# A change to a kernel

A Trainium2 kernel in raw Bass. Each change is traced through the code before it is run; then its result is given, and at the end why.

## The inputs

From the reference program:

~~~python
D_MODEL = 1024
BATCH = 1
SEQ = 256
DEPTH = 2
N_A = DEPTH // 2
N_B = DEPTH - N_A
HEAD_DIM = 64
CHUNK = 128
N_SG = 12
SG_WIDTH = N_SG * HEAD_DIM
DIL_PAIRS = ((128, 1), (512, 4), (2048, 16))
HEADS_PER_DIL = 4
N_DIL_HEADS = HEADS_PER_DIL * len(DIL_PAIRS)
DIL_Q_WIDTH = N_DIL_HEADS * HEAD_DIM
DIL_OUT_WIDTH = HEADS_PER_DIL * HEAD_DIM
N_MEM = 256
MEM_HEADS = 4
MEM_WIDTH = MEM_HEADS * HEAD_DIM
N_EXPERTS = 16
N_EXPERT_GROUPS = 4
EXPERTS_PER_GROUP = N_EXPERTS // N_EXPERT_GROUPS
TOP_K = 2
D_EXPERT = 1024
MOE_BLOCK = 128
ALPHA = (2 * DEPTH) ** 0.25
BETA = (8 * DEPTH) ** -0.25
LN_EPS = 1e-5
ATT_SCALE = 1.0 / math.sqrt(HEAD_DIM)
RET_HEADS = 8
RET_DK = 64
RET_DV = 128
RET_CHUNK = 128
RET_THETA = 10000.0
DSA_HEADS = 8
DSA_DIM = 64
ROT_DIM = DSA_DIM // 4
ROPE_THETA = 500000.0
IDX_HEADS = 4
IDX_DIM = 64
TOPK_MAX = 256
Q_BLOCK = 128
RWKV_HEADS = 8
RWKV_DIM = 64
DECAY_LORA = 64
AAA_LORA = 64
GATE_LORA = 128
RWKV_GN_EPS = 64e-5
D_FF = 2816
RMS_EPS = 1e-6
def setup_inputs(seed=0):
    out = dict(first_inputs(seed))
    for name, value in second_inputs(seed + 1).items():
        if name != "x":
            out[name + "_2"] = value
    return out
def setup_inputs(seed=0):
    import zlib
    import numpy as np
    out = dict(_drawn_inputs(seed))
    spreads = {}
    factors = {'sg_ln_g': 7.659,
     'sg_ln_b': 3.231,
     'norm_ffa_2': 2.7,
     'rwkv_w2_2': 8.0,
     'rwkv_a0_2': 2.848,
     'rwkv_k_k_2': 26.378,
     'rwkv_k_a_2': 5.21,
     'rwkv_ln_w_2': 16.819,
     'rwkv_ln_b_2': 23.986,
     'norm_ffb_2': 4.198,
     'norm_final_2': 22.842}
    for name, (base, spread) in spreads.items():
        noise = np.random.default_rng([zlib.crc32(name.encode()), seed]).standard_normal(out[name].shape)
        drawn = base * np.exp(spread * noise) if base else spread * noise
        out[name] = __import__('jax').numpy.asarray(drawn.astype(out[name].dtype))
    for name, factor in factors.items():
        out[name] = (out[name] * factor).astype(out[name].dtype)
    return out
~~~

## The kernel

This version passes the check below. Parts that the changes do not touch are left out, as marked.

~~~python
from contextlib import ExitStack
import math
import numpy as np
import concourse.bass as bass
from concourse import mybir
F32 = mybir.dt.float32
F32R = mybir.dt.float32r
I32 = mybir.dt.int32
ALU = mybir.AluOpType
ACT = mybir.ActivationFunctionType
AX = mybir.AxisListType
P = 128
D = 1024
KC = D // P
SEQ = 256
T = SEQ // P
LAYERS = 2
# ... lines 18 to 20 left out
DIL_HEADS, DIL_OUT = 12, 4
# ... lines 22 to 24 left out
EXPERTS, GROUPS = 16, 4
CAP = 64
# ... lines 27 to 37 left out
SCALE = 1.0 / math.sqrt(HD)
NEG = -1e30
PAD_LOW = -3e38
MARK = 3e38
# ... lines 42 to 46 left out
BANKS = 4
# ... lines 48 to 77 left out
def constants():
    f = np.float32
    i = np.arange(P)
    s, t = i[:, None], i[None, :]
    one = {}
    one["ident"] = np.eye(P, dtype=f)
# ... lines 84 to 90 stand in the diff
    one["reldist"] = (k - q).astype(f).reshape(P, -1)
    for d in DILATIONS:
        ok = (k <= q) & ((q - k) % d == 0) & ((q - k) // d <= DIL_WINDOW)
        one[f"dil{d}"] = np.where(ok, 0.0, NEG).astype(f).reshape(P, -1)
# ... lines 95 to 114 left out
    two["decay"] = dec.astype(f).reshape(P, -1)
    two["causal"] = np.where(k <= q, 0.0, NEG).astype(f).reshape(P, -1)
    for name, rot, theta in (("ret", HD, 10000.0), ("rot", ROT, 500000.0)):
        inv = (f(theta) ** (-np.arange(0, rot, 2, dtype=f) / f(rot))).astype(f)
        ang = (np.arange(SEQ, dtype=f)[:, None] * inv[None, :]).astype(f)
# ... lines 120 to 125 stand in the diff
        for name, v in part.items():
            at[name] = (n, n + v.shape[1])
            n += v.shape[1]
            cols.append(np.ascontiguousarray(v, f))
        out.append((at, np.ascontiguousarray(np.concatenate(cols, 1))))
    return out
class Counter:
    def __init__(self, semaphore, step=1, start=0):
        self.semaphore, self.step, self.n, self.base = semaphore, step, start, 0
    def value(self, n):
        v = n * self.step
        return v if isinstance(self.base, int) and self.base == 0 else self.base + v
    def next(self, k=1):
        self.n += k
        return self.value(self.n)
    def peek(self):
        return self.value(self.n + 1)
class Ring:
    def __init__(self, size):
        self.size, self.n, self.rounds = size, 0, 0
    def take(self):
        place, turn = self.n % self.size, self.n // self.size
        self.n += 1
        return place, turn
    def value(self, turn, step=1):
        v = turn * step
        return v if isinstance(self.rounds, int) and self.rounds == 0 else self.rounds * step + v
def build(nc, a, out, regions=("A", "moe0", "B", "moe1", "two"), layers_two=LAYERS):
    (c1_at, _), (c2_at, _) = constants()
    NC = max(max(v[1] for v in c1_at.values()), max(v[1] for v in c2_at.values()))
    with ExitStack() as ctx:
        def sb(name, shape, dt=F32):
            return ctx.enter_context(nc.sbuf_tensor(name, shape, dt))
        def sem(name):
            return ctx.enter_context(nc.semaphore(name))
# ... lines 161 to 166 left out
        X = sb("x_tok", [P, T, D])
        XT, XH = sb_twice("x_chan", [P, KC, SEQ])
        H, H_parts = sb_twice("h_tok", [P, T, D])
        GB = sb("norm_gain_bias", [P, 2, D])
        C = sb("tables", [P, NC + 512])
        ARENA = 21760
        W, W_parts = sb_twice("arena", [P, ARENA])
        ps = ctx.enter_context(nc.psum_tensor("psum", [P, 8, 512], F32))
# ... lines 175 to 192 left out
        def tab(at, name, *shape):
            lo, hi = at[name]
            v = C[:, lo:hi]
            if shape:
                v = v.rearrange("p (a b) -> p a b", b=shape[-1])
            return v
        ident = tab(c1_at, "ident")
        def stage_semaphores(tag, slots):
            return ([sem(f"piece_full{b}{tag}") for b in range(BANKS)],
# ... lines 202 to 208 stand in the diff
        s_full, s_free, s_slot, s_acc_full, s_acc_free, s_used, s_v2p, s_a2p, s_v2a, s_a2v = SEMS["A"]
        def use(semaphores):
            nonlocal s_full, s_free, s_slot, s_acc_full, s_acc_free, s_used, s_v2p, s_a2p, s_v2a, s_a2v
            s_full, s_free, s_slot, s_acc_full, s_acc_free, s_used, s_v2p, s_a2p, s_v2a, s_a2v = semaphores
        s_aj = sem("sum_job_used")
        s_result = sem("result_in_x")
        s_nb = sem("passes_known")
        s_hi, s_split = sem("high_parts"), sem("weights_split")
        s_gates = sem("gates_full")
        s_half = sem("expert_rows_used")
        s_x, s_root_known = sem("tokens_ready"), sem("token_roots")
        s_exp = sem("sparse_exponentials")
# ... lines 221 to 230 stand in the diff
            def __init__(self, eng, name):
                self.e, self.name = eng, name
# ... lines 233 to 293 left out
            def high(self, in_h=False):
# ... lines 295 to 297 left out
                before = self.in_high.get(buf)
                self.in_high[buf] = self.jobs.n
                return buf, before
            def skip(self, k=1):
                self.pieces.n += k
            def take(self):
                return self.pieces.take()[0]
            def filled(self):
                return self.pieces.value((self.pieces.n - 1) // BANKS + 1)
            def emptied(self):
                return self.pieces.value((self.pieces.n - 1) // BANKS + 1)
            def read_out(self, n):
                return self.pieces.value(n // BANKS + 2)
# ... lines 311 to 318 left out
            def mm(self, *args, **kw):
                return nc.tensor.matmul(*args, **kw)
# ... lines 321 to 360 left out
        class Stream(Engine):
            before = None
# ... lines 363 to 376 left out
            def load(self, src, n, width):
                s, r = self.jobs.take()
                self.wait_slot(() if self.before is None else (s,))
                self.e.dma_start(ring[:, s, :n * width].rearrange("p (k n) -> p k n", n=width),
                                 src.rearrange("(k p) n -> p k n", p=P)).then_inc(s_slot[s], 16)
# ... lines 382 to 395 left out
        class Relay(Engine):
            def freed(self, jobs=1, pieces=1):
                for _ in range(pieces):
                    b, r = self.pieces.take()
                self.e.wait_ge(s_full[b], self.pieces.value(r + 1))
                self.jobs.n += jobs
                self.e.sem_inc(s_used, jobs)
            def pad(self):
# ... lines 404 to 406 left out
                if k:
                    b, r = (self.pieces.n - 1) % BANKS, (self.pieces.n - 1) // BANKS
                    self.e.wait_ge(s_full[b], self.pieces.value(r + 1))
                    self.jobs.n += k
                    self.e.sem_inc(s_used, k)
        class Lanes(Engine):
            def other_jobs(self, k):
                self.jobs.n += k
            def sync(self):
                self.e.drain()
            def pad(self, owner=False):
                while self.pieces.n % BANKS:
                    if owner:
                        b = self.take()
                        self.e.wait_ge(s_full[b], self.filled())
                        self.e.nop().then_inc(s_free[b], 1)
                    else:
# ... lines 424 to 436 stand in the diff
            elif len(shape) == 3:
                r = r.rearrange("p (a b c) -> p a b c", b=shape[1], c=shape[2])
            return r
# ... lines 440 to 446 left out
        CAT_L, X_L, MEM_H, MEM_L = (view(lo, KC, SEQ, of=W_parts) for lo in (3584, 5632, 0, 7680))
# ... lines 448 to 453 left out
        XG, PM, PG, PGT = lay(KC, P), lay(T, P), lay(T, P), lay(SEQ)
# ... lines 455 to 469 left out
        LSUM, MX, NMX, RCP = (tiny(DIL_HEADS, T) for _ in range(4))
        ST, MVAR, RSTD = tiny(T, 12, 6)[:, :, 0:4, :], tiny(T, 2), tiny(T)
        EPS, LNEPS, READY = tiny(1), tiny(1), tiny(1)
        SGB = tiny(N_SG)
        NORMS = (("ln1_g", 0), ("ln1_b", 0), ("ln1_g", 1), ("ln1_b", 1), ("ln2_g", 0), ("ln2_b", 0))
        NORM_COLS = tiny(len(NORMS) * KC)
        NORM_ROWS = sb("norm_rows", [len(NORMS) * KC, P])
# ... lines 477 to 485 stand in the diff
        LSE, LW = tiny(DIL_HEADS, T), tiny(DIL_HEADS, T)
        LM, LS4 = tiny(DIL_OUT, T), tiny(DIL_OUT, T)
        NPASS = sb("n_passes", [1, 1], I32)
        ones_t = tab(c1_at, "ones")
# ... lines 490 to 497 left out
        def flat(x):
            return x.rearrange("p a b -> p (a b)")
# ... lines 500 to 503 left out
        pe, v, s, g, sp = (Tensor(nc.tensor, "pe"), Lanes(nc.vector, "v"), Lanes(nc.scalar, "s"),
                           Relay(nc.gpsimd, "g"), Stream(nc.sync, "sp"))
# ... lines 506 to 508 left out
        def copy_channels(en, mine, dst, n_chunks, gain=None, bias=None):
            for i, c in enumerate(range(0, n_chunks, 2)):
# ... lines 511 to 516 left out
                for j in range(m):
                    src, o = ps[:, b, j * SEQ:(j + 1) * SEQ], dst[:, c + j, :]
                    if gain is not None:
# ... lines 520 to 522 left out
                        else:
                            last = nc.scalar.activation(o, src, ACT.Identity, scale=gain[:, c + j:c + j + 1],
                                                        bias=bias[:, c + j:c + j + 1])
                    elif mine:
                        last = nc.vector.tensor_copy(o, src)
# ... lines 528 to 537 stand in the diff
                        pe.e.wait_ge(s_free[b], pe.pieces.value((entry + i) // BANKS + 1))
                    for j in range(2):
                        c = 2 * i + j
                        last = nc.tensor.transpose(ps[:, b, j * SEQ + t * P:j * SEQ + (t + 1) * P],
                                                   src[:, t, c * P:(c + 1) * P], ident)
                    if t == T - 1:
                        last.then_inc(s_full[b], 1)
            return entry
        def chunk_ready(entry, k):
            if k % 2 == 0:
                pe.e.wait_ge(s_free[(entry + k // 2) % BANKS], pe.read_out(entry + k // 2))
        def pe_scores(heads, q, k, first_inc=None):
            for h in heads:
                b = pe.take()
                pe.e.wait_ge(s_free[b], pe.emptied())
# ... lines 553 to 558 left out
        def v_scores(heads, probs, bias=None, settle=True):
# ... lines 560 to 578 left out
            elif settle:
                for n in range(v.pieces.n - len(heads), v.pieces.n):
                    v.e.wait_ge(s_free[(n) % BANKS], v.read_out(n))
        def s_scores(heads, probs, bias=False):
            for h in heads:
                if bias:
# ... lines 585 to 587 left out
                    for t in range(T):
                        last = nc.scalar.activation(probs[:, h, t, :], BUF["scores"][:, i, t, :], ACT.Exp,
                                                    bias=NMX[:, h, t:t + 1], accum_out=LSUM[:, h, t:t + 1])
                    last.then_inc(s_a2v, 1)
                else:
# ... lines 593 to 595 left out
                    for t in range(T):
                        last = nc.scalar.activation(probs[:, h, t, :], ps[:, b, t * SEQ:(t + 1) * SEQ], ACT.Exp,
                                                    bias=NMX[:, h, t:t + 1], scale=SCALE,
# ... lines 599 to 607 left out
        def pe_values(heads, probs, val, out_head, first, final, bank0=4):
# ... lines 609 to 614 left out
            def values(h, i, n):
# ... lines 616 to 639 left out
        def v_norm(buf, n, eps, gain=None, bias=None):
# ... lines 641 to 678 left out
        def v_gain_and_bias(loads):
            v.e.wait_ge(s_load["gb"], 16 * loads)
            v.sync()
            for t in range(T):
                nc.vector.tensor_tensor(X[:, t, :], X[:, t, :], GB[:, 0, :], ALU.mult)
            v.sync()
            for t in range(T):
                nc.vector.tensor_tensor(X[:, t, :], X[:, t, :], GB[:, 1, :], ALU.add)
        def s_load_gb(gain, bias, n, wait=True):
# ... lines 688 to 738 left out
        def v_add_experts(l, between=None):
# ... lines 740 to 764 left out
        def pe_a():
# ... lines 766 to 768 left out
            mem, x = (MEM_H, MEM_L), (XH, X_L)
# ... lines 770 to 775 left out
            pe.e.wait_ge(s_free[done % BANKS], pe.read_out(done))
            for i in range(2 * SG // BLK):
# ... lines 778 to 782 left out
                if i == 1:
                    pe.e.wait_ge(s_load["sgw"], 32)
                    for i4 in range(2):
                        pe.transposes([(j * P, SGW[:, i4 * 4 + j, :], P, P) for j in range(4)])
                if i == 2:
                    pe.transposes([(j * P, SGW[:, 8 + j, :], P, P) for j in range(4)])
                    pe.e.wait_ge(s_load["norms"], 16 * len(NORMS))
# ... lines 790 to 793 left out
            pe.e.wait_ge(s_v2p, pe.c["v2p"].next())
            for i in range(3):
                b = pe.take()
                pe.e.wait_ge(s_free[b], pe.emptied())
# ... lines 798 to 802 left out
            pe.e.wait_ge(s_free[(q_piece) % BANKS], pe.read_out(q_piece))
# ... lines 804 to 806 left out
            pe.e.wait_ge(s_v2p, pe.c["v2p"].next())
            pe.to_channels(UG, 6)
            for n in range(3):
                pe.e.wait_ge(s_free[(pe.pieces.n - 1 - n) % BANKS], pe.read_out(pe.pieces.n - 1 - n))
            pe.e.wait_ge(s_acc_free, pe.c["accf"].peek())
# ... lines 812 to 814 left out
            for n in (pe.pieces.n - 2, pe.pieces.n - 1):
                pe.e.wait_ge(s_free[n % BANKS], pe.read_out(n))
# ... lines 817 to 825 stand in the diff
            copy_piece(s, MK[0])
            s_high(XH, None, 6)
# ... lines 828 to 844 left out
            s_part_high()
            s.skip(3)
# ... lines 847 to 852 stand in the diff
            s_root_table()
            s_part_high()
            s.skip(5)
        def v_a():
# ... lines 857 to 869 left out
            v.e.wait_ge(s_load["tables1"], 16)
# ... lines 871 to 889 left out
            v.e.wait_ge(s_load["gb"], 32)
# ... lines 891 to 910 left out
            nc.vector.nop().then_inc(s_v2p, 1)
# ... lines 912 to 916 left out
            nc.vector.tensor_tensor(CAT_L[:, 6:8, :], mem_out, f32(CAT_H[:, 6:8, :]), ALU.subtract).then_inc(s_acc_free, 1)
# ... lines 918 to 938 left out
        def sp_a():
            sp.blocks(a["w_mem_k"][0], 0, MEM_W)
            sp.e.wait_ge(s_load["mem"], 16)
            sp.blocks(a["w_mem_v"][0], 0, MEM_W)
            sp.blocks(a["w_in_a"], 0, (RAW - 2) * BLK)
            sp.e.dma_start(C[:, P:a["tables1"].shape[1]], a["tables1"][:, P:]).then_inc(s_load["tables1"], 16)
# ... lines 945 to 951 stand in the diff
            sp.blocks(a["w_in_a"], (RAW - 2) * BLK, 2 * SG + MEM_W)
            sp.blocks(a["w_mem_k"][1], 0, MEM_W)
# ... lines 954 to 958 left out
        def pe_score_pair(p, q, k):
            banks = []
            for _ in range(2):
                banks.append(pe.take())
                pe.e.wait_ge(s_free[banks[-1]], pe.emptied())
# ... lines 964 to 974 left out
        def pe_value_pair(p, turned, out, val, probs):
            for n in turned:
                pe.e.wait_ge(s_free[n % BANKS], pe.read_out(n))
# ... lines 978 to 981 left out
        def pe_b():
            pe.stage("B")
            entry = pe_turn_tokens(X)
# ... lines 985 to 990 left out
            pe.e.wait_ge(s_free[q_piece % BANKS], pe.read_out(q_piece))
# ... lines 992 to 1001 left out
            def values(p, turned):
# ... lines 1003 to 1055 left out
        def s_b():
# ... lines 1057 to 1060 left out
            gain, bias = norm_col("ln2_g", 0), norm_col("ln2_b", 0)
            for c in range(0, KC, 2):
                b = s.take()
                s.e.wait_ge(s_full[b], s.filled())
                for j in range(2):
                    last = nc.scalar.activation(XH[:, c + j, :], ps[:, b, j * SEQ:(j + 1) * SEQ], ACT.Identity,
                                                scale=gain[:, c + j:c + j + 1], bias=bias[:, c + j:c + j + 1])
# ... lines 1068 to 1125 left out
        def v_b():
# ... lines 1127 to 1241 left out
            nc.vector.tensor_tensor(flat(B_CAT_L[:, 2:4, :]), ps[:, 7, :], flat(f32(CAT_H[:, 2:4, :])),
                                    ALU.subtract).then_inc(s_acc_free, 1)
# ... lines 1244 to 1282 left out
            return {2: (None if l == 0 else 5, 4), 3: (2, 3)}.get(j, (None, None))
        def spare_loaded(l, i):
# ... lines 1285 to 1316 stand in the diff
                opened = [pe.take() for _ in range(2)]
                for b in opened:
                    pe.e.wait_ge(s_free[b], pe.emptied())
                return opened
            def step(j, opened, act, spares=(None, None)):
                rows = []
                for spare in spares:
# ... lines 1324 to 1327 left out
                    else:
                        pe.e.wait_ge(s_spare[spare], spare_loaded(l, spare))
# ... lines 1330 to 1341 left out
            def half_step(half, opened):
                rows = []
                for e in range(2):
                    slot = pe.job()
                    pe.e.wait_ge(s_slot[slot], pe.landed())
                    rows.append(COLUMN_ROWS[slot])
                for kk in range(2):
                    for e in range(2):
# ... lines 1350 to 1367 stand in the diff
                read(gathered[0])
                gate = two_pieces()
                step(0, gate, XG)
                return gate, gathered[1]
            def rest(begun, first=False):
                gate, second_half = begun
                up = two_pieces()
                step(0, up, XG)
                for j in range(1, 4):
                    if j == 2:
                        read(second_half)
                    step(j, gate, XG, (0, 1) if first and j == 3 else (None, None))
                    step(j, up, XG)
            def down(last=False, first=False):
                up_piece = pe.pieces.n - 2
                pe.e.wait_ge(s_v2p, pe.c["v2p"].next())
# ... lines 1384 to 1415 left out
                gate = begin(gathered)
                read_turned()
                for half in range(2):
                    read(down_piece + half)
# ... lines 1420 to 1432 stand in the diff
                    rest(down())
            loops(pe, l, later_pairs(pe), body)
            down(last=True)
        def s_moe(l):
            s.stage(f"moe{l}")
            s_stds()
            copy_channels(s, 0, XT, KC, norm_col("ln1_g", l), norm_col("ln1_b", l))
            s.e.wait_ge(s_v2a, s.c["v2a"].next())
            nc.scalar.activation(flat(PR), flat(LG), ACT.Exp).then_inc(s_a2v, 1)
            if l == 0:
                s_load_rows()
            s.skip(2)
            def evict(dst):
                b = s.take()
                s.e.wait_ge(s_full[b], s.filled())
                nc.scalar.activation(dst, ps[:, b, 0:dst.shape[1]], ACT.Copy).then_inc(s_free[b], 1)
            def pair(last):
# ... lines 1450 to 1459 left out
                for t in range(T):
                    evict(PGT[:, t * P:(t + 1) * P])
                evict(YD[:, 0:512])
                if last:
# ... lines 1464 to 1470 stand in the diff
            s_load_gb(a["ln2_g"][l], a["ln2_b"][l], D, wait=False)
# ... lines 1472 to 1476 left out
        def v_moe(l):
# ... lines 1478 to 1482 left out
            v_hat(1)
# ... lines 1484 to 1493 stand in the diff
            v.sync()
            def over_experts(x):
                return x.unsqueeze(2).broadcast_to([P, T, EXPERTS])
            nc.vector.tensor_tensor(LG[:, :, :], logits, over_experts(MX[:, 0, :]), ALU.subtract).then_inc(s_v2a, 1)
            v.sync()
            nc.vector.nop().then_inc(s_free[b], 1)
            v.e.wait_ge(s_a2v, v.c["a2v"].next())
            nc.vector.tensor_reduce(LSUM[:, 0, :], PR[:, :, :], AX.X, ALU.add)
# ... lines 1502 to 1511 stand in the diff
            nc.vector.tensor_tensor(TOP2[:, :, :], of[:, :, 0:2], of[:, :, 2:4], ALU.max)
# ... lines 1513 to 1518 left out
            v.sync()
# ... lines 1520 to 1566 stand in the diff
                cols = bass.ds(pr * 2, 2)
                nc.vector.tensor_copy(POS2[:, :, :], PSEL[:, :, cols])
                nc.vector.tensor_copy(GT2[:, :, :], GATES[:, :, cols])
                v.sync()
                nc.vector.tensor_scalar(PSEL[:, :, cols], POS2[:, :, :], -float(CAP), None, ALU.add)
                for t in range(T):
                    for e in range(2):
                        last = nc.vector.tensor_scalar(PM[:, t, e * CAP:(e + 1) * CAP], iota, POS2[:, t, e:e + 1],
                                                       None, ALU.is_equal)
                return last
# ... lines 1577 to 1582 left out
            def evict(dst):
                b = v.take()
                v.e.wait_ge(s_full[b], v.filled())
                nc.vector.tensor_copy(dst, ps[:, b, :]).then_inc(s_free[b], 1)
            def pair(i, last):
# ... lines 1588 to 1590 left out
                else:
                    gates_in_places()
                    v.sync()
                    places(later_pair(v, i + 1)).then_inc(s_v2p, 1)
                v.skip(2)
                for half in range(2):
# ... lines 1597 to 1599 left out
                    v.e.wait_ge(s_free[gate % BANKS], v.read_out(gate))
# ... lines 1601 to 1604 left out
                if not last:
                    evict(flat(XG[:, 4:8, :]))
                v.skip(T + 1)
                if last:
# ... lines 1609 to 1615 stand in the diff
            nc.vector.tensor_reduce(CNT[:, 4:5], CNT[:, 1:SEQ // CAP], AX.X, ALU.add)
# ... lines 1617 to 1623 stand in the diff
                    pair(i * 2 + (1 + k), False)
            loops(v, l, later_pairs(v), body)
            pair(PAIRS - 1, True)
        def g_moe(l):
            g.stage(f"moe{l}")
            g.skip(6 + 2)
            def steps_done(n, ring_jobs=2):
                for _ in range(n):
                    g.e.wait_ge(s_half, g.c["half"].next())
                    g.jobs.n += ring_jobs
                    if ring_jobs:
# ... lines 1635 to 1660 left out
        def sp_moe(l):
            sp.stage(f"moe{l}")
            used, old = sp.before
            def rows_of_expert(w, e, j, pr):
                src = a[w][l, bass.ds(pr * 2 + e, 1), j * 2 * P:(j + 1) * 2 * P, :]
                sp.e.lower_val(src.offset * 4)
                return src.rearrange("o (p k) n -> p (o k) n", p=P)
            def one(w, e, j, pr):
                sl, r = sp.jobs.take()
                src = rows_of_expert(w, e, j, pr)
                sp.wait_slot()
                sp.e.dma_start(EXPERT_ROWS[sl], src).then_inc(s_slot[sl], 16)
# ... lines 1673 to 1681 left out
            def spare(i, w, e, j):
                sp.e.dma_start(spare_rows(l)[i], rows_of_expert(w, e, j, 0)).then_inc(s_spare[i], 16)
            def spare_half(i, half, w, e, j):
                src = rows_of_expert(w, e, j, 0)[:, :, half * 512:(half + 1) * 512]
                sp.e.dma_start(spare_rows(l)[i][half], src).then_inc(s_spare[i], 16)
# ... lines 1687 to 1708 left out
            else:
# ... lines 1710 to 1714 left out
                sp.e.wait_ge(SEMS["B"][3], 1)
                first_turns(SLOTS + 1)
                sp.e.wait_ge(SEMS["B"][3], 2)
# ... lines 1718 to 1720 left out
            spare(0, "w_gate", 0, 3)
            spare(1, "w_gate", 1, 3)
            if l == 0:
# ... lines 1724 to 1737 stand in the diff
                sp.enter(f"moe{l}", (i, 1))
                for k in range(2):
# ... lines 1740 to 1743 left out
            for half in range(2):
                for e in range(2 * PAIRS - 2, 2 * PAIRS):
                    sl, r = sp.jobs.take()
                    src = a["w_down"][l, e, 3 * 2 * P:4 * 2 * P, half * 512:(half + 1) * 512]
                    sp.wait_slot()
                    sp.e.dma_start(COLUMN_ROWS[sl], src.rearrange("(p k) n -> p k n", p=P)).then_inc(s_slot[sl], 16)
# ... lines 1750 to 1775 left out
        IS, RL, WORKD, MASK = lay(T, SEQ), lay(T, SEQ), lay(T, SEQ), lay(T, SEQ)
# ... lines 1777 to 1804 left out
        def v_rms(between=None):
# ... lines 1806 to 1812 left out
        def s_rate(t):
# ... lines 1814 to 1816 left out
            nc.scalar.activation(RSTD[:, t:t + 1], SS[:, t:t + 1], ACT.Sqrt, bias=EPS[:, :],
                                 scale=1.0 / D).then_inc(s_root_known, 1)
# ... lines 1819 to 1823 left out
        def s_part_high(in_h=False):
            sl = s.job()
            buf, before = s.high(in_h)
# ... lines 1827 to 1853 left out
        def pe_tok(act, entry=None, first_inc=None, late=None):
# ... lines 1855 to 1876 left out
        def pe_chan(act, entry=None):
# ... lines 1878 to 1887 left out
        def s_high(dst, gain, n_chunks=KC, first=0):
# ... lines 1889 to 1895 left out
        def v_low(dst, high, gain, n_chunks=KC, first=0):
# ... lines 1897 to 1965 left out
        def s_ffn(gain, ahead=None):
# ... lines 1967 to 1988 left out
        def v_ffn(gain, ahead=None):
# ... lines 1990 to 2464 left out
        def pe_headsum(src, n_chunks=4):
# ... lines 2466 to 3143 left out
    (_, tables1), (_, tables2) = constants()
# ... lines 3145 to 3162 left out
~~~

## The check

Each version is built for the chip and then run in the instruction-level simulator with its race detector on. The run must end, and the outputs must be finite and agree with the reference within bounds. A version can fail by a data race, a semaphore race, a deadlock, NaN or inf, wrong values, a read of memory that it has not written, or a refusal by the build. The simulator fills memory that was never written with NaN and refuses most reads of bytes that still belong to an earlier tile. The race detector takes semaphore waits and drains, with what follows from them, as order. Queue order serves between TensorE's matmuls and transposes, except in the row-tile case below; on another engine it does not order a compute instruction's write after an earlier compute instruction's read, whatever the distance. It also counts as data races, when nothing orders them, two engines on one PSUM bank and 32-partition quadrant, reads included; two matmuls from different row tiles of one tiling mode into one bank and quadrant; and two Pool instructions in which different Q7 cores both read or both write the same 16 partitions, the cores being counted from each operand's start partition. A wait on an engine's compute instruction covers its earlier compute instructions. Most reads of SBUF or PSUM bytes last written under another tensor's name are refused, padding included.

## Change 1, to the kernel above

~~~diff
--- before.py
+++ after.py
@@ -84,7 +84,7 @@
     one["before"] = (s < t).astype(f)
     one["ones"] = np.ones((P, P), f)
     one["zeros"] = np.zeros((P, P), f)
-    one["iota"] = np.broadcast_to(np.arange(CAP, dtype=f), (P, CAP))
+    one["iota"] = np.broadcast_to(np.arange(CAP, dtype=f) + 1, (P, CAP))
     one["causal_qp"] = (s <= t).astype(f)
     q = (i[:, None, None] + P * np.arange(T)[None, :, None])
     k = np.arange(SEQ)[None, None, :]
@@ -120,6 +120,8 @@
         for fn, g in (("cos", np.cos), ("sin", np.sin)):
             v = g(ang.astype(np.float64)).astype(f).reshape(T, P, rot // 2).transpose(1, 0, 2)
             two[f"{name}_{fn}"] = v.reshape(P, -1)
+    row, col = i[:, None], np.arange(EXPERTS)[None, :]
+    one["group_sum"] = np.where(row < 96, row % 32 == col, row - 112 == col).astype(f)
     out = []
     for part in (one, two):
         at, n, cols = {}, 0, []
@@ -202,7 +204,8 @@
                     [sem(f"piece_free{b}{tag}") for b in range(BANKS)],
                     [sem(f"slot_loaded{s}{tag}") for s in range(slots)],
                     sem("acc_full" + tag), sem("acc_free" + tag), sem("slots_used" + tag),
-                    sem("vector_to_tensor" + tag), sem("scalar_to_tensor" + tag),
+                    sem("vector_to_tensor" + tag),
+                    sem(("expert_counts" if "moe" in tag else "scalar_to_tensor") + tag),
                     sem("vector_to_scalar" + tag), sem("scalar_to_vector" + tag))
         RING_OF = {"A": RAW, "moe0": EXPERT_SLOTS, "B": RAW, "moe1": EXPERT_SLOTS, "two": RAW}
         SEMS = {r: stage_semaphores("_" + r, slots) for r, slots in RING_OF.items()}
@@ -221,10 +224,11 @@
         s_factors = sem("dilated_factors_known")
         s_room = sem("arena_free_for_experts")
         s_routed = sem("channels_read_by_router")
+        s_counts = {l: SEMS[f"moe{l}"][7] for l in range(LAYERS)}
         s_gained = sem("gain_and_bias_read")
         s_spare = [sem(f"spare_rows_loaded{i}") for i in range(SPARES)]
         s_load = {n: sem(f"loaded_{n}") for n in
-                  ("norms", "x", "mem", "tables1", "tables2", "ident", "sgw", "router", "brouter", "gb", "rows", "lora", "w0")}
+                  ("norms", "x", "mem", "tables1", "tables2", "ident", "sgw", "router", "route_bias_cols", "gb", "rows", "lora", "w0")}
         s_out = sem("stored")
         block = ctx.enter_context(nc.Block())
         class Engine:
@@ -424,13 +428,13 @@
                         self.skip()
                 while self.jobs.n % self.jobs.size:
                     self.jobs.n += 1
-        small = sb("small", [P, 1152])
+        small = sb("small", [P, 1200])
         tiny_at = [0]
         def tiny(*shape):
             size = int(np.prod(shape))
             lo = tiny_at[0]
             tiny_at[0] += size
-            assert tiny_at[0] <= 1152
+            assert tiny_at[0] <= 1200
             r = small[:, lo:lo + size]
             if len(shape) == 2:
                 r = r.rearrange("p (a b) -> p a b", b=shape[1])
@@ -477,9 +481,12 @@
         TOP2, LOW2, BEST = tiny(T * GROUPS, 2), tiny(T * GROUPS, 2), tiny(T * GROUPS)
         SGBR = sb("sg_bias_rows", [N_SG, P])
         WR = sb("router_weights", [P, KC, EXPERTS])
+        WR_FLAT = WR.rearrange("p k n -> p (k n)")
+        LOGIT_PARTS = sb("logit_parts", [P, SEQ])
         BR = tiny(EXPERTS)
         LG, PR, SEL, E01, GATES, POS, PSEL = (tiny(T, EXPERTS) for _ in range(7))
-        GSUM, PAIR = tiny(T, 12), tiny(T, 4)
+        GSUM, PAIR, TOP_GROUP = tiny(T, 12), tiny(T, 4), tiny(T, 8)
+        GATHER_COLS = tiny(LAYERS * 2, KC)
         WORK, WORK2, TOP = tiny(T, 24), tiny(T, 24), tiny(T, 8)
         CNT = tiny(8)
         POS2, GT2 = tiny(T, 2), tiny(T, 2)
@@ -528,10 +535,12 @@
                     else:
                         last = nc.scalar.activation(o, src, ACT.Copy)
                 last.then_inc(s_free[b], 1)
-        def pe_turn_tokens(src=H, ready=None):
+        def pe_turn_tokens(src=H, ready=None, between=None):
             entry = pe.pieces.n
             banks = [pe.take() for _ in range(KC // 2)]
             for t in range(T):
+                if t and between is not None:
+                    between()
                 pe.e.wait_ge(ready or s_v2p, pe.c["x" if ready else "v2p"].next())
                 for i, b in enumerate(banks):
                     if t == 0:
@@ -817,9 +826,8 @@
         def s_a():
             s.e.dma_start(C[:, 0:P], a["tables1"][:, 0:P]).then_inc(s_load["ident"], 16)
             s.e.dma_start(H[:, :, :], a["mem"].rearrange("(t p) n -> p t n", p=P)).then_inc(s_load["mem"], 16)
+            s.e.dma_start(X[:, :, :], a["x"].rearrange("(t p) n -> p t n", p=P)).then_inc(s_load["x"], 16)
             s_part_high()
-            s.e.wait_ge(s_load["mem"], 16)
-            s.e.dma_start(X[:, :, :], a["x"].rearrange("(t p) n -> p t n", p=P)).then_inc(s_load["x"], 16)
             s_high(MEM_H, None)
             s_part_high()
             s_part_high()
@@ -847,6 +855,10 @@
             s_scores(MH, PRB)
             copy_piece(s, MV[1])
             s_values(MH)
+            for i in range(LAYERS):
+                for j, x in enumerate((a["ln1_g"], a["ln1_b"])):
+                    s.e.dma_start(GATHER_COLS[:, 2 * i + j, :].rearrange("p (j k) -> p j k", k=2),
+                                  x[i].rearrange("(j q k) -> q j k", q=P, k=2)).then_inc(s_load["route_bias_cols"], 16)
             s_load_gb(a["ln1_g"][0], a["ln1_b"][0], D)
             s_high(CAT_H, None, 6)
             s_part_high()
@@ -945,7 +957,7 @@
             sp.e.dma_start(SGW[:, :, :], a["sg_w"].rearrange("g p q -> p g q")).then_inc(s_load["sgw"], 16)
             sp.e.dma_start(SGBR[:, :], a["sg_b"]).then_inc(s_load["sgw"], 16)
             sp.e.dma_start(WR[:, :, :], a["w_router"].rearrange("(k p) n -> p k n", p=P)).then_inc(s_load["router"], 16)
-            sp.e.dma_start(BR[:, :], a["b_router"].partition_broadcast(P)).then_inc(s_load["brouter"], 16)
+            sp.e.dma_start(BR[:, :], a["b_router"].partition_broadcast(P)).then_inc(s_load["route_bias_cols"], 16 + 16 * 2 * LAYERS)
             for i, (name, l) in enumerate(NORMS):
                 sp.e.dma_start(NORM_ROWS[i * KC:(i + 1) * KC, :], a[name][l:l + 1, :].rearrange("o (c p) -> (o c) p", p=P))\
                     .then_inc(s_load["norms"], 16)
@@ -1285,32 +1297,45 @@
             return {4: (32, 48)[l], 5: 16}.get(i, 16 * (l + 1))
         def pe_moe(l):
             pe.stage(f"moe{l}")
-            entry = pe_turn_tokens(X)
             pe.e.wait_ge(s_load["router"], 16)
             pe.e.wait_ge(s_load["tables1"], 16)
+            pe.e.wait_ge(s_acc_free, pe.c["accf"].next())
+            accumulators = [4, 5, 6, 7]
+            def clear(n):
+                for _ in range(n):
+                    pe.mm(ps[:, accumulators.pop(0), :], tab(c1_at, "zeros"), C[:, 0:512], start=True, stop=True)
+            def keep_busy(n):
+                b = pe.pieces.n % BANKS
+                pe.e.wait_ge(s_free[b], pe.pieces.value(pe.pieces.n // BANKS + 1))
+                for _ in range(n):
+                    pe.mm(ps[:, b, :], ident, C[:, 0:512], start=True, stop=True)
+            clear((1, 3)[l])
+            entry = pe_turn_tokens(X, between=lambda: clear((2, 1)[l]))
+            clear(len(accumulators))
             b = pe.take()
             pe.e.wait_ge(s_free[b], pe.emptied())
-            for t in range(T):
-                for k in range(KC):
-                    if t == 0:
-                        chunk_ready(entry, k)
-                    last = pe.mm(ps[:, b, t * EXPERTS:(t + 1) * EXPERTS], XT[:, k, t * P:(t + 1) * P], WR[:, k, :],
-                                 start=(k == 0), stop=(k == KC - 1))
+            for k in range(KC):
+                group = k % 4
+                cols = EXPERTS * (k - 1 if group == 3 else k)
+                chunk_ready(entry, k)
+                last = pe.mm(ps[32 * group:32 * group + 32, b, 256:512], WR_FLAT[:, cols:cols + 32], XT[:, k, :],
+                             start=(k < 4), stop=(k >= 4))
+            last.then_inc(s_routed, 1)
+            pe.e.wait_ge(s_v2p, pe.c["v2p"].next())
+            for t in range(T):
+                last = pe.mm(ps[:, b, t * EXPERTS:(t + 1) * EXPERTS], LOGIT_PARTS[:, t * P:(t + 1) * P],
+                             tab(c1_at, "group_sum"), start=True, stop=True)
             last.then_inc(s_full[b], 1)
-            pe.e.wait_ge(s_acc_free, pe.c["accf"].next())
-            zeros = tab(c1_at, "zeros")
-            for i in range(4):
-                last = pe.mm(ps[:, 4 + i, :], zeros, flat(XT[:, 0:2, :]), start=True, stop=True)
-            last.then_inc(s_routed, 1)
+            keep_busy(7)
             pe.e.wait_ge(s_v2p, pe.c["v2p"].next())
             b = pe.take()
             pe.e.wait_ge(s_free[b], pe.emptied())
             before = tab(c1_at, "before")
             pe.mm(ps[:, b, 0:16], before, E01[:, 0, :], start=True, stop=True)
             pe.mm(ps[:, b, 16:32], ones_t, E01[:, 0, :], start=True, stop=False)
-            pe.mm(ps[:, b, 16:32], before, E01[:, 1, :], start=False, stop=True)
+            pe.mm(ps[:, b, 16:32], before, E01[:, 1, :], start=False, stop=True).then_inc(s_full[b], 1)
             pe.mm(ps[:, b, 32:48], ones_t, E01[:, 0, :], start=True, stop=False)
-            pe.mm(ps[:, b, 32:48], ones_t, E01[:, 1, :], start=False, stop=True).then_inc(s_full[b], 1)
+            pe.mm(ps[:, b, 32:48], ones_t, E01[:, 1, :], start=False, stop=True).then_inc(s_counts[l], 1)
             def pair_rows(x, k):
                 return x.rearrange("p (j q k) -> p j k q", q=P, k=2)[:, k // 2, k % 2, :]
             def two_pieces():
@@ -1350,18 +1375,15 @@
                         last = pe.mm(ps[e * CAP:(e + 1) * CAP, opened[half], :], HT[:, 6 + kk, e * CAP:(e + 1) * CAP],
                                      rows[e][:, kk, :], start=False, stop=(kk == 1))
                 last.then_inc(s_full[opened[half]], 1)
-            def gather(i, piece=None):
-                if piece is None:
-                    pe.take()
-                    piece = pe.pieces.n - 1
-                b = piece % BANKS
-                pe.e.wait_ge(s_free[b], pe.pieces.value(piece // BANKS + 1))
+            def gather(i):
+                b = pe.take()
+                pe.e.wait_ge(s_free[b], pe.emptied())
                 for kk in range(4):
                     for t in range(T):
                         last = pe.mm(ps[:, b, kk * P:(kk + 1) * P], pair_rows(X[:, t, :], i * 4 + kk), PM[:, t, :],
                                      start=(t == 0), stop=(t == T - 1))
                 last.then_inc(s_full[b], 1)
-                return piece
+                return pe.pieces.n - 1
             def read(piece):
                 pe.e.wait_ge(s_free[piece % BANKS], pe.read_out(piece))
             def begin(gathered):
@@ -1420,13 +1442,9 @@
                     for t in range(T):
                         scatter(t, half)
                 return gate
+            keep_busy(2)
             pe.e.wait_ge(s_v2p, pe.c["v2p"].next())
-            first_half = gather(0)
-            pe.take()
-            second_half = pe.pieces.n - 1
-            begun = begin([first_half, second_half])
-            gather(1, second_half)
-            rest(begun, True)
+            rest(begin([gather(0), gather(1)]), True)
             rest(down(first=True))
             def body(i):
                 for _ in range(2):
@@ -1464,7 +1482,14 @@
                     evict(YD[:, 512:1024])
                 else:
                     s.skip()
-            evict(flat(XG[:, 0:4, :]))
+            b = s.take()
+            s.e.wait_ge(s_load["route_bias_cols"], 16 + 16 * 2 * LAYERS)
+            s.e.wait_ge(s_full[b], s.filled())
+            for k in range(4):
+                gain, bias = (GATHER_COLS[:, 2 * l + x, k:k + 1] for x in range(2))
+                last = nc.scalar.activation(XG[:, k, :], ps[:, b, k * P:(k + 1) * P], ACT.Identity,
+                                            scale=gain, bias=bias)
+            last.then_inc(s_free[b], 1)
             s.skip()
             pair(False)
             s.e.wait_ge(s_full[(s.pieces.n - 1) % BANKS], s.filled())
@@ -1484,10 +1509,11 @@
             copy_channels(v, 1, XT, KC, norm_col("ln1_g", l), norm_col("ln1_b", l))
             nc.vector.memset(GSUM[:, :, :], PAD_LOW)
             nc.vector.memset(WORK2[:, :, :], PAD_LOW)
-            v_gain_and_bias(4 + 4 * l)
-            v.sync()
-            nc.vector.nop().then_inc(s_gained, 1)
+            nc.vector.memset(TOP_GROUP[:, :, :], PAD_LOW)
+            v.sync()
             b = v.take()
+            v.e.wait_ge(s_routed, l + 1)
+            nc.vector.tensor_copy(LOGIT_PARTS[:, :], ps[:, b, 256:512]).then_inc(s_v2p, 1)
             v.e.wait_ge(s_full[b], v.filled())
             logits = ps[:, b, 0:T * EXPERTS].rearrange("p (t n) -> p t n", t=T)
             nc.vector.tensor_reduce(MX[:, 0, :], logits, AX.X, ALU.max)
@@ -1502,10 +1528,9 @@
             v.sync()
             nc.vector.reciprocal(RCP[:, 0, :], LSUM[:, 0, :])
             v.sync()
-            nc.vector.tensor_tensor(PR[:, :, :], PR[:, :, :], over_experts(RCP[:, 0, :]), ALU.mult)
-            v.sync()
-            v.e.wait_ge(s_load["brouter"], 16)
-            nc.vector.tensor_tensor(SEL[:, :, :], PR[:, :, :], BR.unsqueeze(1).broadcast_to([P, T, EXPERTS]), ALU.add)
+            v.e.wait_ge(s_load["route_bias_cols"], 16 + 16 * 2 * LAYERS)
+            for t in range(T):
+                nc.vector.scalar_tensor_tensor(SEL[:, t, :], PR[:, t, :], RCP[:, 0, t:t + 1], BR[:, :], ALU.mult, ALU.add)
             v.sync()
             of = SEL.rearrange("p t (g j) -> p (t g) j", g=GROUPS)
             gs = GSUM[:, :, 0:GROUPS]
@@ -1520,47 +1545,35 @@
             nc.vector.tensor_tensor(gs, BEST.rearrange("p (t g) -> p t g", t=T),
                                     LOW2[:, :, 1].rearrange("p (t g) -> p t g", t=T), ALU.max)
             v.sync()
-            def mark_best(values, n, best, out):
-                for t in range(T):
-                    nc.vector.max(TOP[:, t, :], values[:, t, :])
-                v.sync()
-                nc.vector.memset(TOP[:, :, best:8], PAD_LOW)
-                v.sync()
-                for t in range(T):
-                    nc.vector.match_replace(WORK[:, t, 0:n + 8], TOP[:, t, :], values[:, t, :], MARK)
-                v.sync()
-                return nc.vector.tensor_scalar(out, WORK[:, :, 0:n], MARK, None, ALU.is_equal)
-            mark_best(GSUM, GROUPS, 1, PAIR[:, :, :])
+            nc.vector.tensor_reduce(TOP_GROUP[:, :, 0], gs, AX.X, ALU.max)
+            v.sync()
+            for t in range(T):
+                nc.vector.match_replace(WORK[:, t, 0:GROUPS + 8], TOP_GROUP[:, t, :], GSUM[:, t, :], MARK)
+            v.sync()
+            nc.vector.tensor_scalar(PAIR[:, :, :], WORK[:, :, 0:GROUPS], MARK, -2 * NEG, ALU.is_equal, ALU.mult)
             v.sync()
             w2 = WORK2[:, :, 0:EXPERTS].rearrange("p t (g j) -> p t g j", g=GROUPS)
             sel = SEL.rearrange("p t (g j) -> p t g j", g=GROUPS)
-            in_best = PAIR.unsqueeze(3).broadcast_to([P, T, GROUPS, EXPERTS // GROUPS])
-            for t in range(T):
-                nc.vector.tensor_tensor(w2[:, t], sel[:, t], in_best[:, t], ALU.mult)
-            v.sync()
-            nc.vector.tensor_scalar(PAIR[:, :, :], PAIR[:, :, :], -NEG, NEG, ALU.mult, ALU.add)
-            v.sync()
-            for t in range(T):
-                nc.vector.tensor_tensor(w2[:, t], w2[:, t], in_best[:, t], ALU.add)
-            v.sync()
-            mark_best(WORK2, EXPERTS, 2, E01[:, :, :]).then_inc(s_v2p, 1)
+            room = PAIR.unsqueeze(3).broadcast_to([P, T, GROUPS, EXPERTS // GROUPS])
+            for t in range(T):
+                nc.vector.scalar_tensor_tensor(w2[:, t], room[:, t], NEG, sel[:, t], ALU.add, ALU.min)
+            v.sync()
+            for t in range(T):
+                nc.vector.max(TOP[:, t, :], WORK2[:, t, :])
+            v.sync()
+            nc.vector.memset(TOP[:, :, 2:8], PAD_LOW)
+            v.sync()
+            for t in range(T):
+                nc.vector.match_replace(WORK[:, t, :], TOP[:, t, :], WORK2[:, t, :], MARK)
+            v.sync()
+            nc.vector.tensor_scalar(E01[:, :, :], WORK[:, :, 0:EXPERTS], MARK, None, ALU.is_equal).then_inc(s_v2p, 1)
+            nc.vector.tensor_tensor(PR[:, :, :], PR[:, :, :], over_experts(RCP[:, 0, :]), ALU.mult)
             v.sync()
             nc.vector.tensor_tensor(GATES[:, :, :], PR[:, :, :], E01[:, :, :], ALU.mult)
-            nc.vector.tensor_scalar(POS[:, :, :], E01[:, :, :], 1e4, -1e4, ALU.mult, ALU.add)
-            v.sync()
-            nc.vector.tensor_reduce(LSUM[:, 0, :], GATES[:, :, :], AX.X, ALU.add)
-            v.sync()
-            nc.vector.reciprocal(RCP[:, 0, :], LSUM[:, 0, :])
-            v.sync()
-            for t in range(T):
-                nc.vector.tensor_scalar(GATES[:, t, :], GATES[:, t, :], RCP[:, 0, t:t + 1], None, ALU.mult)
             b = v.take()
             v.e.wait_ge(s_full[b], v.filled())
-            nc.vector.tensor_tensor(PSEL[:, :, :], ps[:, b, 0:32].rearrange("p (t n) -> p t n", t=T),
-                                    E01[:, :, :], ALU.mult)
-            nc.vector.tensor_reduce(CNT[:, 0:1], ps[:, b, 32:48], AX.X, ALU.max).then_inc(s_free[b], 1)
-            v.sync()
-            nc.vector.tensor_tensor(PSEL[:, :, :], PSEL[:, :, :], POS[:, :, :], ALU.add)
+            nc.vector.scalar_tensor_tensor(PSEL[:, :, :], ps[:, b, 0:32].rearrange("p (t n) -> p t n", t=T), 1.0,
+                                           E01[:, :, :], ALU.add, ALU.mult)
             v.sync()
             iota = tab(c1_at, "iota")
             def places(pr):
@@ -1609,7 +1622,23 @@
                     v.skip()
                 else:
                     evict(YD[:, 512:1024])
-            places(0).then_inc(s_v2p, 1)
+            for t in range(T):
+                for x in range(2):
+                    last = nc.vector.tensor_scalar(PM[:, t, x * CAP:(x + 1) * CAP], iota, PSEL[:, t, x:x + 1],
+                                                   None, ALU.is_equal)
+            last.then_inc(s_v2p, 1)
+            nc.vector.tensor_reduce(LSUM[:, 0, :], GATES[:, :, :], AX.X, ALU.add)
+            nc.vector.tensor_copy(POS2[:, :, :], PSEL[:, :, 0:2])
+            v.sync()
+            nc.vector.reciprocal(RCP[:, 0, :], LSUM[:, 0, :])
+            nc.vector.tensor_scalar(PSEL[:, :, 0:2], POS2[:, :, :], -float(CAP), None, ALU.add)
+            v.sync()
+            for t in range(T):
+                nc.vector.tensor_scalar(GATES[:, t, :], GATES[:, t, :], RCP[:, 0, t:t + 1], None, ALU.mult)
+            v.e.wait_ge(s_counts[l], 1)
+            nc.vector.tensor_reduce(CNT[:, 0:1], ps[:, b, 32:48], AX.X, ALU.max).then_inc(s_free[b], 1)
+            v.sync()
+            nc.vector.tensor_copy(GT2[:, :, :], GATES[:, :, 0:2])
             for m in range(1, SEQ // CAP):
                 nc.vector.tensor_scalar(CNT[:, m:m + 1], CNT[:, 0:1], float(m * CAP), None, ALU.is_gt)
             v.sync()
@@ -1617,7 +1646,17 @@
             v.sync()
             nc.vector.tensor_copy(NPASS[0:1, 0:1], CNT[0:1, 4:5]).then_inc(s_nb, 1)
             v.skip()
-            evict(flat(XG[:, 4:8, :]))
+            b = v.take()
+            v.e.wait_ge(s_load["route_bias_cols"], 16 + 16 * 2 * LAYERS)
+            v.e.wait_ge(s_full[b], v.filled())
+            for k in range(4):
+                gain, bias = (GATHER_COLS[:, 2 * l + x, 4 + k:5 + k] for x in range(2))
+                last = nc.vector.tensor_scalar(XG[:, 4 + k, :], ps[:, b, k * P:(k + 1) * P], gain, bias,
+                                               ALU.mult, ALU.add)
+            last.then_inc(s_free[b], 1)
+            v_gain_and_bias(4 + 4 * l)
+            v.sync()
+            nc.vector.nop().then_inc(s_gained, 1)
             pair(0, False)
             def body(i):
                 for k in range(2):
@@ -1724,14 +1763,15 @@
                 spare_half(4, 1, "w_down", 1, 2)
             for sl in range(SLOTS + 4, EXPERT_SLOTS - 1):
                 first_turn(sl)
-            sp.e.wait_ge(s_gained, l + 1)
-            spare(3, "w_down", 1, 3)
             sp.e.wait_ge(s_routed, l + 1)
             first_turn(EXPERT_SLOTS - 1)
             for j in (1, 2):
                 for e, i in enumerate(down_spares(l, j)):
                     if i is None:
                         one("w_down", e, j, 0)
+                if j == 1:
+                    sp.e.wait_ge(s_gained, l + 1)
+                    spare(3, "w_down", 1, 3)
             gate_and_up(1)
             steps = later_pairs(sp)
             with sp.e.Fori(0, steps) as i:
~~~

### Trace

1. Hunks in order.
- `iota` becomes 1..64, and `group_sum` [128,16] joins the tables.
- Semaphore 7 of a moe stage becomes `expert_counts`, aliased as `s_counts`. `s_load["brouter"]` becomes `s_load["route_bias_cols"]`.
- `small` grows from 1152 to 1200 columns.
- New names are `WR_FLAT`, `LOGIT_PARTS`, `TOP_GROUP` and `GATHER_COLS`.
- `pe_turn_tokens` gains `between`.
- The x load moves ahead of the first `s_part_high`.
- Four `GATHER_COLS` loads are issued from ScalarE.
- The BR load changes semaphore and increment.
- `pe_moe` gets early clears, column-tiled logits, `keep_busy` and split counts.
- Gathers are no longer deferred.
- `s_moe` and `v_moe` apply gain and bias while evicting XG.
- Routing arithmetic is rewritten, and gates, counts and `v_gain_and_bias` move later.
- `sp_moe` moves its wait on `s_gained`.

2. Tables and logits. For k=0,1,2 the columns are 0:32, 16:48 and 32:64, so chunk k lies in rows 0..15 of its quadrant. For k=3 the columns are 32:64, so chunk 3 lies in rows 112..127. For k=7 they are 96:128, again rows 112..127. k=6 also uses 96:128, with its own chunk in the first 16 rows. `group_sum` takes `row % 32 == col` below 96 and `row - 112 == col` above, which picks exactly these rows. The neighbouring-chunk products are finite and meet zeros. Values agree.

3. Accumulation bits. `start=(k < 4)` opens one group per quadrant, and k=4..7 adds in the same quadrant. The Trainium skill's PSUM page keeps zero regions per bank and quadrant, so the four groups do not clear one another. They are column tiles of full K, not row tiles. All 128 partitions of 256:512 are written before `tensor_copy(LOGIT_PARTS...)`, which waits for `s_routed >= l + 1`. PE waits for the copy's `s_v2p` before writing 0:32 of that bank, so the copy and those writes do not meet.

4. Clears. For l=0 they run 1, then 2 between tokens, then 1; for l=1 they run 3, 1, 0. Banks 4..7 are each cleared once. The moving data `C[:, 0:512]` is table data behind `s_load["tables1"]`, and finite data times zero is zero. Could the earlier `s_acc_free` wait hang? Its vector increment is in left-out lines. The printed code from `copy_channels` on contains no removed increment, so no cycle is shown.

5. Piece counts. Turned tokens take pieces 0..3, logits 4, positions 5, and gathers 6 and 7, a total of 8, which matches `g.skip(6 + 2)`. Vector takes 4, takes 5, skips 6 and takes 7; Scalar takes 6 and skips 7. `keep_busy(7)` writes bank 1 after piece 1 is freed, and `keep_busy(2)` writes bank 2 after piece 2 is freed. Both use the same free value that the following take would wait for. The counts close.

6. Load semaphore of BR and `GATHER_COLS`. Which increments can meet its wait? ScalarE issues two loops of LAYERS=2 by two tensors, each `.then_inc(s_load["route_bias_cols"], 16)`, which is 4 × 16 = 64. SyncE issues

`sp.e.dma_start(BR[:, :], ...).then_inc(s_load["route_bias_cols"], 16 + 16 * 2 * LAYERS)`

which adds 16 + 64 = 80 by itself. The total is therefore 144. Every consumer waits for `16 + 16 * 2 * LAYERS` = 80.

7. Follow the arrivals. If BR completes alone, the value is 80 and the wait passes with no gather column landed. If the four ScalarE loads complete first, the value is 64, and 16 of BR's 80 are enough. The Trainium skill's DMA page says that an increment above 16 has its excess added by the sequencer, and that only the full amount proves the data landed. So those 16 may be the excess, not the landing. The two issuing queues have no order between their completions. The wait at 80 can be met by different sets of increments, and covers neither BR nor `GATHER_COLS` for certain.

8. Does another wait cover these loads? ScalarE has no other wait for them after issue in the printed lines, and issue on its own queue is not completion. Vector's first use is

`v.e.wait_ge(s_load["route_bias_cols"], 16 + 16 * 2 * LAYERS)`

just before `SEL` reads BR. The XG evictions on ScalarE and VectorE repeat the same value. The old dedicated BR semaphore with 16 is gone. Nothing printed closes this. It is a semaphore race, with a possible data race on the bytes behind it.

9. Routing arithmetic. PAIR becomes 2e30 for the best group and 0 elsewhere. Adding NEG gives ±1e30, and the min with `sel` keeps the best group's scores. `TOP_GROUP` has PAD_LOW in columns 1..7. GSUM pads also match PAD_LOW, but only columns 0:4 are used. PSEL is (position+1) × E01, with 0 for unselected experts, which an iota of 1..64 never matches. Subtracting CAP later keeps them below 1. Drains stand between dependent steps. This part closes.

10. Split counts. `s_full[b]` is now incremented on the matmul that finishes 16:32, and then two matmuls write `ps[:, b, 32:48]` with no wait. Vector waits for `s_full[b]` and reads `ps[:, b, 0:32]` in `scalar_tensor_tensor`. Is that read ordered with the last two writes? `v.e.wait_ge(s_counts[l], 1)` comes much later, after the PM writes. Disjoint columns do not help, since the check and the Trainium skill's PSUM page go by bank and quadrant. This is a second fault, an unordered bank conflict. It lies later than step 8: E01 comes after SEL, and PE waits for E01 before these matmuls.

11. Remaining places. `spare(3, ...)` still waits for `s_gained`, now behind the j=1 down loads. Vector raises it before `pair(0, False)`, after gathers that do not need the spare. X is read by gathers before gain, and their piece 7 is complete before `v_gain_and_bias`. The new affine form on XG supplies gain and bias per row k, matching `pair_rows`' (j q k) layout. The x load writes X with no reader in the printed lines around it.

12. Weighing. Two faults stand: the wait of 80 on a semaphore that reaches 144 from two unordered queues, and the early `s_full` on a shared bank. The first is met earlier, at the BR wait in moe0, and holds on every schedule as an ambiguous wait. The second follows after E01. The forecast is a semaphore race, with a reported bank or data race as the nearest alternative.

Verdict before the run: it fails with a semaphore race (chance of passing: 4 in 100).

### Result

The version failed with a semaphore race.

~~~text
SemaphoreRace: DVE (I-16617) waits for semaphore $250 loaded_route_bias_cols >= 80, which can be met by SP (I-22637) (incremented it to 80) and also by SP (I-22637) (incremented it to 80), Activation (I-19964) (incremented it to 96), Activation (I-19965) (incremented it to 112), Activation (I-19966) (incremented it to 128), Activation (I-19967) (incremented it to 144): on hardware the wait may pass after either.
~~~

## Trying a fix

Steps 6 and 7 found this fault: SP I-22637 is the `BR` load and takes $250 to 80 by itself, while Activation I-19964 to I-19967, the four `GATHER_COLS` loads, carry it on to 144. The wait for 80 needs every load to add 16.

~~~diff
--- before.py
+++ after.py
@@ -958,5 +958,5 @@
             sp.e.dma_start(SGBR[:, :], a["sg_b"]).then_inc(s_load["sgw"], 16)
             sp.e.dma_start(WR[:, :, :], a["w_router"].rearrange("(k p) n -> p k n", p=P)).then_inc(s_load["router"], 16)
-            sp.e.dma_start(BR[:, :], a["b_router"].partition_broadcast(P)).then_inc(s_load["route_bias_cols"], 16 + 16 * 2 * LAYERS)
+            sp.e.dma_start(BR[:, :], a["b_router"].partition_broadcast(P)).then_inc(s_load["route_bias_cols"], 16)
             for i, (name, l) in enumerate(NORMS):
                 sp.e.dma_start(NORM_ROWS[i * KC:(i + 1) * KC, :], a[name][l:l + 1, :].rearrange("o (c p) -> (o c) p", p=P))\
~~~

One `BR` load and four `GATHER_COLS` loads now add 16 each, so 80 is the total and every printed wait for 80 requires all five. Nothing is allocated and no instruction is added. The main risk is what the early stop hid: step 10's two matmuls into `ps[:, b, 32:48]` after `s_full[b]`, in the bank that VectorE then reads. That conflict may show as a data race. Chance of passing: 42 in 100.

The patched version failed with a data race.

~~~text
PsumBankConflict: PSUM bank conflict (core 0): DVE READ(psum) and the earlier PE WRITE(psum) both use PSUM bank 1, partitions 0-31, and nothing orders them: the earlier instruction is PE instruction #864 and engine DVE is only synchronized with PE instructions through #862. Two engines may not access one 2048-byte PSUM bank within the same 32-partition quadrant at the same time, reads included and whether or not their bytes overlap (here partitions 0-127 on PE and 0-127 on DVE): the bank is one single-ported RAM per partition and the hardware does not arbitrate. On trn2 the NEFF runs to completion and NRT reports TRAINIUM_NC_ERROR_TYPE_PSUM_COLLISION (NRT_EXEC_COMPLETED_WITH_ERR, code 1004), a colliding read can return corrupted data and a colliding Activation or DVE write is mostly dropped; measured for every pairing of a PE write, an Activation read or write and a DVE read or write in one block, clean across quadrants and across banks. Order the two with a semaphore wait, or put them on different banks. (neuron-cc's scheduler fences such pairs, in a pass concourse does not run; Til
~~~

### A second try, on top of the first

The first fault is gone and step 10's hidden one shows. VectorE reads `ps[:, b, 0:32]` in bank 1 after `s_full[b]`, incremented by the matmul that finishes columns 16:32. Recounted, that is PE #862, and the two matmuls into 32:48 are #863 and #864; the message names #864 as unordered. Moving `s_full[b]` off the last matmul set this off. The message is cut after its advice to order the two or use different banks. The count matmuls can start after the positions are read. PE's next `s_v2p` wait supplies this: VectorE increments it from the `PM` writes, which follow that read and a drain. Issuing them there keeps split counts. Piece 5's bank stays held until the `CNT` read, which waits for `s_counts[l]`.

~~~diff
--- before.py
+++ after.py
@@ -1335,6 +1335,4 @@
             pe.mm(ps[:, b, 16:32], ones_t, E01[:, 0, :], start=True, stop=False)
             pe.mm(ps[:, b, 16:32], before, E01[:, 1, :], start=False, stop=True).then_inc(s_full[b], 1)
-            pe.mm(ps[:, b, 32:48], ones_t, E01[:, 0, :], start=True, stop=False)
-            pe.mm(ps[:, b, 32:48], ones_t, E01[:, 1, :], start=False, stop=True).then_inc(s_counts[l], 1)
             def pair_rows(x, k):
                 return x.rearrange("p (j q k) -> p j k q", q=P, k=2)[:, k // 2, k % 2, :]
@@ -1445,4 +1443,6 @@
             keep_busy(2)
             pe.e.wait_ge(s_v2p, pe.c["v2p"].next())
+            pe.mm(ps[:, b, 32:48], ones_t, E01[:, 0, :], start=True, stop=False)
+            pe.mm(ps[:, b, 32:48], ones_t, E01[:, 1, :], start=False, stop=True).then_inc(s_counts[l], 1)
             rest(begin([gather(0), gather(1)]), True)
             rest(down(first=True))
~~~

Bank 1 now alternates: PE positions, VectorE read, PE counts, VectorE read, each behind a semaphore. `keep_busy(2)` and the gathers use banks 2 and 3, and the outer `b` still names bank 1. The `s_v2p` increment does not depend on the counts, so no cycle forms; `start=True` clears bits, and the old positions are no longer needed. Piece counts stay unchanged. The remaining risk is a later hidden fault around the moved `s_gained` wait or the gain loads. Chance of passing: 77 in 100.

The patched version passed the check.

The run confirms both cures together; the patched version was not run on a chip. The second patch cures the bank conflict by order and keeps the separate count signal. It gives up the overlap of the two count matmuls with VectorE's later routing work up to the `PM` writes. They could also stand after the two gathers, since only the `CNT` read waits for them; that place was not run.

## Why change 1 failed

Two rules decide the case. By the first message, the wait for 80 can be met by the `BR` increment alone or together with the four Activation increments. That is a race because those four are ordered neither after the wait nor after the increments that it counts. By the second, and by the check and the Trainium skill's PSUM page, two engines on one bank and 32-partition quadrant need an order between them, whatever the columns.

Before the change, `BR` had a semaphore of its own with an increment and a wait of 16, and `s_full[b]` stood on the last count matmul, so its wait covered all writes to that bank.

A chip could be harmed by both (not run). A wait met by the excess may pass before `BR` or `GATHER_COLS` lands, though the loads are issued well before use. A bank collision can return wrong data to the read and ends the run with an error status.

The trace in hindsight. The forecast was right. Step 6 decided it, by adding 64 and 80 to 144 against a wait of 80; step 7 drew the early pass. Step 10 holds too: once the first fault was mended, the run reported the bank conflict that it had named, and step 12 had ranked the two in the order in which they showed. Step 4 rested partly on left-out lines for the `s_acc_free` increment; the patched version ran to its end with that wait unchanged, so the hang doubted there did not occur. Step 4 is wrong on one point: columns 0:128 of `C[:, 0:512]` are loaded by ScalarE on `s_load["ident"]`, and only the columns from 128 on stand behind `s_load["tables1"]`. This does not touch either fault.

To carry over. When loads from several queues are moved onto one semaphore, add up every increment times its loop trips and compare the sum with each wait. A wait below the full sum does not prove that all of the loads have landed. It is sound for the loads that it counts only where the other increments are ordered after the wait or after the increments that it counts. When a completion increment moves to an earlier instruction, check what the later ones still write in the same PSUM bank and quadrant.
